# A change to a kernel

A Trainium2 kernel in raw Bass. Each change is traced through the code before it is run; then its result is given, and at the end why.

## The inputs

From the reference program:

~~~python
D_MODEL = 1024
BATCH = 1
SEQ = 512
DEPTH = 1
DEC_BATCH = 8
DEC_SEQ = 4
PAST_LEN = 256
PAGE_SIZE = 128
RET_HEADS = 4
RET_DK = 128
RET_DV = 128
RET_WIDTH = RET_HEADS * RET_DV
RET_CHUNK = 128
MOBA_HEADS = 8
MOBA_DH = 64
MOBA_WIDTH = MOBA_HEADS * MOBA_DH
MOBA_BLOCK = 256
MOBA_TOPK = 3
MOBA_QBLOCK = 128
N_GROUPS = 4
EXPERTS_PER_GROUP = 8
N_EXPERTS = N_GROUPS * EXPERTS_PER_GROUP
EXPERT_TOPK = 2
EXPERT_HIDDEN = 128
ALPHA = (2 * DEPTH) ** 0.25
BETA = (8 * DEPTH) ** -0.25
LN_EPS = 1e-5
W_IN = 4 * RET_WIDTH + 3 * MOBA_WIDTH + 2 * D_MODEL
kernel_name = "hybrid_retention_moba_hmoe_step"
F32 = jnp.float32
~~~

The reference program's inputs, by name, type and shape:

~~~text
x_prompt: float32 [1, 512, 1024]
x_sample: float32 [8, 4, 1024]
cache_k: float32 [1, 20, 128, 8, 64]
cache_v: float32 [1, 20, 128, 8, 64]
state_ret: float32 [1, 8, 4, 128, 128]
page_table: int32 [8, 2]
w_in: float32 [1, 1024, 5632]
b_merge: float32 [1, 2048]
gn_g: float32 [1, 512]
w_br_ret: float32 [1, 512, 1024]
w_br_moba: float32 [1, 512, 1024]
w_out: float32 [1, 1024, 1024]
ln1_g: float32 [1, 1024]
ln1_b: float32 [1, 1024]
w_router_group: float32 [1, 1024, 4]
b_router_group: float32 [1, 4]
w_router_expert: float32 [1, 4, 1024, 8]
b_router_expert: float32 [1, 4, 8]
w_exp_gate: float32 [1, 32, 1024, 128]
w_exp_up: float32 [1, 32, 1024, 128]
w_exp_down: float32 [1, 32, 128, 1024]
ln2_g: float32 [1, 1024]
ln2_b: float32 [1, 1024]
~~~

## The kernel

This version passes the check below. Parts that the changes do not touch are left out, as marked.

~~~python
from contextlib import ExitStack
import numpy as np
import concourse.bass as bass
from concourse import mybir
F32 = mybir.dt.float32
F32R = mybir.dt.float32r
I32 = mybir.dt.int32
U32 = mybir.dt.uint32
ALU = mybir.AluOpType
ACT = mybir.ActivationFunctionType
AX = mybir.AxisListType.X
P = 128
D = 1024
KD = D // P
NP, NS = 512, 32
T = NP + NS
HALF = T // 2
TT = NP // P + 1
SB, SL = 8, 4
PAST, PAGE = 256, 128
NPG = PAST // PAGE
RH, MH, DH = 4, 8, 64
G = 512
NE, NG, EPG = 32, 4, 8
CAP = 64
PAIRS = NE // 2
SLOTS = 11
OVT = (2 * T) // CAP + 1
OVP = (OVT + 1) // 2
COLS = PAIRS + OVP
EVEN = COLS + COLS % 2
EMPTY = 2048
ROWS = 2 * T + COLS
ALPHA = 2.0 ** 0.25
EPS = 1e-5
# ... lines 36 to 45 stand in the diff
CO = {}
_o = 0
for _n, _w in _CW:
    CO[_n] = (_o, _w)
    _o += _w
NCONST = _o
def constants():
    c = np.zeros((P, NCONST), np.float64)
    def put(name, rows, val):
        o, w = CO[name]
        c[:rows, o:o + w] = np.asarray(val, np.float64).reshape(rows, w)
    p = np.arange(P)
    put("ident", P, np.eye(P))
    put("before", P, (p[:, None] < p[None, :]))
    put("ones", P, np.ones((P, P)))
    put("iota", P, np.tile(p, (P, 1)))
    d = np.arange(512)[None, :] - 384 - p[:, None]
    put("dist", P, np.where(d <= 0, d, -BIG))
# ... lines 64 to 70 stand in the diff
    dt = (j[None, :] - j[:, None])
    put("sdecay", NS, np.stack([np.where(same & (dt >= 0), ks * np.exp(g * np.maximum(dt, 0)), 0) for g in lg], 1))
    put("qdec_s", P, np.tile(np.stack([np.exp(g * (j % SL + 1)) for g in lg], 0)[None], (P, 1, 1)))
    put("kdec_s", NS, np.stack([ks * np.exp(g * (SL - 1 - j % SL)) for g in lg], 1))
    put("bcol", P, np.tile((np.arange(SB)[:, None] == j[None, :] // SL)[None], (P, 1, 1)))
    put("brow", P, np.tile(j[:, None] // SL == np.arange(SB)[None, :], (RH, 1)))
    hp = np.arange(4)[None, :, None] * 2 + (p[:, None, None] // DH)
    put("headmask", P, (hp == np.arange(MH)[None, None, :]))
    s_of, h_of, q_of = p // NS, p % NS // SL, p % SL
    slope = np.array(SLOPES)[h_of]
    past = slope[:, None] * (np.arange(PAST)[None, :] - (PAST + q_of)[:, None])
    new = [np.where((j[None, :] // SL == 4 * g + s_of[:, None]) & (q_of[:, None] >= j[None, :] % SL),
                    slope[:, None] * (j[None, :] % SL - q_of[:, None]), -BIG) for g in range(2)]
    put("sbias", P, np.concatenate([new[0], past, new[1]], 1))
    put("own", P, h_of[:, None] == np.arange(MH)[None, :])
    put("fold", P, (s_of * SL + q_of)[:, None] == np.arange(4 * SL)[None, :])
    put("fold2", P, p[:, None] % CAP == np.arange(CAP)[None, :])
    put("i4", P, np.tile(np.arange(NG), (P, 1)))
    put("i8", P, np.tile(np.arange(EPG), (P, 1)))
    put("e64", P, np.tile(CAP * np.arange(NE), (P, 1)))
    tok = p[:, None] + P * np.arange(TT)[None, :]
    put("tokid", P, np.stack([np.where(tok < T, tok + c_ * T - EMPTY, 0) for c_ in range(2)], 1))
    put("valid", P, tok < T)
    put("iv", P, np.tile(np.arange(OVT), (P, 1)))
    put("eps", P, np.full((P, 1), EPS))
# ... lines 96 to 98 left out
        self.eng, self.sem, self.n = eng, sem, 0
# ... lines 100 to 107 left out
def hybrid_step(nc, xT_d, x_d, w_tiles, w_out_d, w_router, b_router, b_merge, gn_g, ln1_g, ln1_b, ln2_g, ln2_b,
# ... lines 109 to 111 left out
    with ExitStack() as ctx:
        def sb(name, shape, dt=F32):
            return ctx.enter_context(nc.sbuf_tensor(name, shape, dt))
        def sem(name):
            return ctx.enter_context(nc.semaphore(name))
        OM, TM = 0, 2560
        XT = TM + 5 * 2560
        FM = XT + KD * T
        RING = 5120
        EW = 3 * D
        ARENA = RING + 8 * EW
        WO = RING
        assert FM + 16 * T <= ARENA and WO + 10 * D <= XT
        def under(pad, tensors):
            with ExitStack() as here:
                if pad:
                    here.enter_context(nc.sbuf_tensor(f"pad_{tensors[0][0]}", [P, pad], F32))
                return [here.enter_context(nc.sbuf_tensor(n, shape, F32R)) for n, shape in tensors]
        w_hi1, w_lo1 = under(0, [("w_hi1", [P, D]), ("w_lo1", [P, D])])
        o_r, = under(FM, [("o_parts", [P, 16, T])])
        M_LO, R_LO, M_HI, R_HI = 0, 4, 8, 12
        m_lo, = under(XT, [("merged_lo", [P, KD, T])])
        wo_early, = under(WO, [("w_out_early", [P, 5, 2, D])])
        arena = sb("arena", [P, ARENA])
        def tile3(base, a, b, rows=P):
            return arena[0:rows, base:base + a * b].rearrange("p (a b) -> p a b", a=a)
# ... lines 138 to 140 left out
        fm = tile3(FM, 16, T)
        rk_t, rv_t, rg_t, mv_t = (tm[:, g] for g in (RK, RV, RG, MV))
        x_tm = tile3(0, TT, D)
        def expert(s):
            if s >= 8:
                return (cst[:, P:P + EW], scratch[:, 2048:2048 + EW],
                        w_ring[:, :, :].rearrange("p a n -> p (a n)")[:, 0:EW])[s - 8]
            at = RING + (s + 5) % 8 * EW
# ... lines 149 to 154 stand in the diff
        work = sb("work", [P, 2 * KD * T])
        def wo_part(k, lo):
            return wo_early[:, k, lo, :] if k < 5 else wo_late[:, k - 5, lo, :]
        def wo_raw(k):
            return arena[:, WO + (2 * k + 1) * D:WO + (2 * k + 2) * D] if k < 5 else work[:, (2 * k - 9) * D:(2 * k - 8) * D]
# ... lines 160 to 162 left out
        xgT = work[:, 2048:4096].rearrange("p (u k t) -> p u k t", u=2, k=KD)
        yo = work[:, 4352:6400].rearrange("p (u n) -> p u n", u=2)
        sg = work[:, 6400:6656].rearrange("p (u n) -> p u n", u=2)
        hid = work[:, 6656:6912].rearrange("p (u n) -> p u n", u=2)
        hidT = work[:, 6912:7168].rearrange("p (u n) -> p u n", u=2)
        picked = arena[:, RING:RING + 8 * D].rearrange("p (t g n) -> p t g n", t=4, g=2)
        dg = work[:, 8192:8704].rearrange("p (g t n) -> p g t n", g=2, t=4)
        w_ring = sb("w_ring", [P, 4, D])
        xg = [work[:, 0:1024], work[:, 1024:2048], w_ring[:, 3, :], work[:, 7168:8192]]
        cst = sb("cst", [P, NCONST])
        wr = sb("wr", [P, KD, NG + NE])
        br = sb("br", [P, NG + NE])
        bm = sb("bm", [P, 16])
        w_hi0, w_lo0 = under(3072, [("w_hi0", [P, D]), ("w_lo0", [P, D])])
        w_hi, w_lo = [w_hi0, w_hi1], [w_lo0, w_lo1]
        scratch = sb("scratch", [P, 5120])
        small = sb("small", [P, 2, 9])
        lg_m = scratch[:, 0:2560].rearrange("p (u n) -> p u n", u=2)
        sd = scratch[:, 2560:3584].rearrange("p (u n) -> p u n", u=2)
        past_st = cst[:, CO["room"][0]:CO["room"][0] + 6 * P].rearrange("p (u c v) -> p u c v", u=2, c=3)
        qbd = scratch[:, 3840:4864].rearrange("p (c q) -> p c q", c=4)
        qds = scratch[:, 4864:4992].rearrange("p (h q) -> p h q", h=RH)
        sds = scratch[:, 4992:5120].rearrange("p (h q) -> p h q", h=RH)
# ... lines 186 to 189 left out
        qm = w_ring[:, 3, 512:1024].rearrange("p (s h q) -> p s h q", s=4, h=RH)
# ... lines 191 to 194 left out
        lg_s = sb("lg_s", [P, NS + PAST])
# ... lines 196 to 198 left out
        gng = arena[:, 2048:2048 + G]
# ... lines 200 to 205 left out
        rtr = work[:, 4096:6400]
        logs = work[:, 6700:6700 + TT * 36].rearrange("p (t n) -> p t n", t=TT)
        nmax, ssum = small[:, 0, 0:8], small[:, 1, 0:8]
        nmax_s, ssum_s = small[:, 0, 8:9], small[:, 1, 8:9]
        gstat = sb("gstat", [P, RH * 4 + 1, 6])
        gmv = sb("gmv", [P, RH * 4 + 1, 2])
        gstd = sb("gstd", [P, RH * 4 + 1])
        lst = sb("lst", [P, 2, 2, 6])
        lmv = sb("lmv", [P, 2, 2])
        lsd = sb("lsd", [P, 2 * TT])
# ... lines 216 to 225 stand in the diff
        pt_i = sb("pt_i", [1, SB * NPG], I32)
        ps = ctx.enter_context(nc.psum_tensor("ps", [P, 8, 512], F32))
        def C(name, rows=P):
            o, w = CO[name]
            return cst[0:rows, o:o + w]
        ident = C("ident")
# ... lines 232 to 236 left out
        s_cst = sem("constants_loaded")
# ... lines 238 to 245 left out
        s_proj = sem("proj_done")
        s_pev = sem("proj_evacuated")
# ... lines 248 to 250 left out
        s_kst = sem("k_stored")
        s_out = sem("outputs_stored")
        s_hi = sem("weights_high_parts")
        s_xs = sem("x_piece_split")
# ... lines 255 to 261 stand in the diff
        s_ohm = sem("moba_high_parts")
        s_olo = sem("branch_low_parts")
        s_spl = sem("gate_and_branch_weights_split")
        s_tile = sem("gate_and_branch_tiles_done")
# ... lines 266 to 307 left out
        s_tri = sem("rank_matrices_ready")
# ... lines 309 to 312 left out
        s_idx = sem("slot_tokens_ready")
# ... lines 314 to 334 left out
        s_yg = [sem(f"rows_loaded{t}") for t in range(TT)]
# ... lines 336 to 407 left out
        def _(sp):
# ... lines 409 to 429 left out
            sp.dma_start(cst[:, P:NCONST], const_d[:, P:NCONST]).then_inc(s_cst, 16)
# ... lines 431 to 446 left out
            sp.dma_start(kp, tm[:, MK, 0:4, :]).then_inc(s_kst, 16)
            sp.dma_start(ks_, tm[0:NS, MK, 4, :]).then_inc(s_kst, 16)
            sp.wait_ge(s_trd, 2 + 20)
            sp.dma_start(vp, tm[:, MV, 0:4, :]).then_inc(s_out, 16)
            sp.dma_start(vs_, tm[0:NS, MV, 4, :]).then_inc(s_out, 16)
# ... lines 452 to 507 left out
            sp.dma_start(x_tm[:, 0:4, :], x_d[0:NP].rearrange("(t p) n -> p t n", p=P)).then_inc(s_x, 16)
            sp.dma_start(x_tm[0:NS, 4, :], x_d[NP:T]).then_inc(s_x, 16)
# ... lines 510 to 513 left out
            def load_parts(s, rows):
                sp.dma_start(expert(s)[:, 0:GU], rows[:, 0:GU]).then_inc(s_e[s], 16)
                sp.dma_start(expert(s)[:, GU:EW], rows[:, GU:EW]).then_inc(s_ed[s], 16)
# ... lines 517 to 520 left out
            for t in range(TT):
                sp.wait_ge(s_x1, t + 1)
                rows = P if t < 4 else NS
                sp.dma_start(x1_d[t * P:t * P + rows], x_tm[0:rows, t, :]).then_inc(s_x1s, 16)
# ... lines 525 to 549 left out
                        sp.dma_start(expert(s), experts_d[bass.ds(e, 1)].rearrange("o p n -> (o p) n")
                                     ).then_inc(s_ovw, 16)
            for u in range(2):
                sp.wait_ge(s_ys[u], 16 * PAIRS // 2)
# ... lines 554 to 566 stand in the diff
            sp.wait_ge(s_finl, 1)
            sp.dma_start(y_sample.rearrange("b l n -> (b l) n"), x_tm[0:NS, 4, :]).then_inc(s_out, 16)
            sp.wait_ge(s_sto, 32)
            sp.wait_ge(s_x1s, 16 * TT)
# ... lines 571 to 574 left out
        def _(pe):
            mm = nc.tensor.matmul
            def tr(out, in_, rows):
                return nc.tensor.transpose(out, in_, ident[0:rows, 0:rows])
# ... lines 579 to 583 left out
            def project_split(b, bank, half, x_hi, x_lo, first=False):
                for k in range(KD):
                    if first and k % (KD // XQ) == 0:
                        pe.wait_ge(s_xs, k // (KD // XQ) + 1)
                    m = split_products(ps[:, bank, 0:HALF], b, k, x_hi, x_lo, k,
                                       slice(half * HALF, (half + 1) * HALF), k == 0, k == KD - 1)
# ... lines 590 to 592 left out
            def group(i, token_major):
                for j in range(4):
                    n = 4 * i + j
                    pe.wait_ge(s_sp, n + 1)
                    pe.wait_ge(s_pev, n + 1)
                    project_split(j % 2, 2 * (j % 2), 0, xa_hi, xa_lo, first=j == 0 and token_major)
                    project_split(j % 2, 2 * (j % 2) + 1, 1, xa_hi, xa_lo).then_inc(s_proj, 1)
# ... lines 600 to 604 left out
            def turn(n, j):
                pe.wait_ge(s_pev, n + 3)
# ... lines 607 to 611 left out
                tr(ps[0:NS, b + 1, 0:P], stage[:, j % 2, NP:T], P).then_inc(s_tr, 1)
# ... lines 613 to 616 left out
            pe.wait_ge(s_pev, 30)
            pe.wait_ge(s_trd, 22)
            pe.wait_ge(s_fmc, 10)
            pe.wait_ge(s_cst, 16)
            def scores(jb):
# ... lines 622 to 625 left out
                if jb[0] == "inner":
                    for h in range(RH):
                        m = mm(ps[0:NS, b, h * NS:(h + 1) * NS], fm[:, 4 * FM_OF[RK] + h, NP:T],
                               fm[:, 4 * FM_OF[RQ] + h, NP:T], start=True, stop=True)
                elif jb[0] == "moba":
                    _, p, u, qb = jb
                    rows = slice(u * DH, (u + 1) * DH)
                    m = mm(ps[:, b, 0:P * (qb + 1)], fm[rows, 4 * FM_OF[MQ] + p, qb * P:(qb + 1) * P],
# ... lines 634 to 640 stand in the diff
                               start=True, stop=True)
                elif jb[0] == "samp":
                    g = jb[1]
                    new, past = new_past(g)
# ... lines 645 to 650 left out
                    for c in range(4):
                        m = mm(ps[:, b, new], qbd[:, c, 4 * g * NS:4 * (g + 1) * NS],
                               fm[:, 4 * FM_OF[MK] + c, NP:T], start=c == 0, stop=c == 3, skip_group_check=True)
                else:
                    _, g, h = jb
                    rows = slice(h * NS, (h + 1) * NS)
# ... lines 657 to 659 left out
                    m = mm(ps[:, b, :], kd4[rows, :], vm[rows, :, :].rearrange("p s v -> p (s v)"),
# ... lines 661 to 847 left out
            pe.wait_ge(s_tri, 1)
            before, ones = earlier[:, 0:P], earlier[:, P:2 * P]
# ... lines 850 to 896 left out
            pe.wait_ge(s_idx, 1)
# ... lines 898 to 928 left out
            for t in range(TT):
                if t == 4:
                    pe.wait_ge(s_cen, 1)
                pe.wait_ge(s_yg[t], 32)
                for half in range(2):
# ... lines 934 to 937 left out
                    for g in range(2):
                        m = mm(ps[g * CAP:(g + 1) * CAP, 2 * t + half, :], dg[:, g, t], picked[:, t, g, cols],
# ... lines 940 to 942 left out
        def _(act):
            A = nc.scalar.activation
# ... lines 945 to 953 left out
            act.sem_inc(s_pev, 2)
            def to_stage(i, copied):
                for j in range(4):
                    n = 4 * i + j
                    act.wait_ge(s_proj, n + 1)
# ... lines 959 to 961 left out
                    A(stage[:, j % 2].rearrange("p (h c) -> p h c", h=2), ps[:, 2 * (j % 2):2 * (j % 2) + 2, 0:HALF],
                      ACT.Identity).then_inc(s_pev, 1)
            with act.Fori(0, 2) as i:
                to_stage(i, True)
            act.wait_ge(s_fmc, 10)
            with act.Fori(2, 5) as i:
                to_stage(i, False)
# ... lines 969 to 980 stand in the diff
                if p == 0:
                    act.wait_ge(s_sp, 27)
                else:
                    act.wait_ge(s_su, used(("moba", p - 1, 1, 3)))
                for u in range(2):
                    m = A(bt[:, u], C("dist"), ACT.Identity, scale=SLOPES[2 * p + u])
                m.then_inc(s_bt, 1)
            def probs(jb):
                act.wait_ge(s_su, used(jb))
                if jb[0] == "moba":
                    _, p, u, qb = jb
                    l, at = logit(u, qb), 4 * u + qb
                    A(l, l, ACT.Exp, bias=nmax[:, at:at + 1], scale=-1.0, accum_out=ssum[:, at:at + 1]).then_inc(s_exp, 1)
                else:
                    A(lg_s[:], lg_s[:], ACT.Exp, bias=nmax_s, scale=-1.0, accum_out=ssum_s).then_inc(s_exp, 1)
            def copy_probs(jb):
                act.wait_ge(s_t, turns_done(jb))
                b = t_bank(T_IDX[jb])
                if jb[0] == "moba":
                    _, p, u, kb = jb
                    if p > 0:
                        act.wait_ge(s_o, done("pv", p - 1))
                    A(probs_t(u, kb), ps[:, b, 0:NP - kb * P], ACT.Identity).then_inc(s_tu, 1)
                else:
                    if jb[1] > 0:
                        act.wait_ge(s_o, done("sampv", 0))
                    A(pt_n[:, 0:2, :].rearrange("p k q -> p (k q)"), ps[:, b, 0:2 * P], ACT.Identity)
                    A(pt_n[0:NS, 2, :], ps[0:NS, b, 2 * P:3 * P], ACT.Identity).then_inc(s_tu, 1)
            biases(0)
            for kind, jb in ORDER:
# ... lines 1011 to 1016 left out
                elif kind == "O" and jb[0] == "pv":
                    act.wait_ge(s_o, O_IDX[jb] + 1)
                    A(o_r[:, M_HI + jb[1], 0:NP], ps[:, o_bank(jb), :], ACT.Identity).then_inc(s_ohm, 1)
                elif kind == "O" and jb == ("sel", 1):
                    act.wait_ge(s_ou, done("sel", 1))
                    act.wait_ge(s_qs, 1)
                    A(o_r[:, M_HI:M_HI + 4, NP:T], oTs, ACT.Identity).then_inc(s_otc, 1)
                elif (kind, jb) == ("N", ("std",)):
                    act.wait_ge(s_gst, 1)
                    A(gstd[:], gmv[:, :, 1], ACT.Sqrt, bias=C("eps")).then_inc(s_gsq, 1)
            def gate_values(m):
# ... lines 1028 to 1032 left out
                A(gate_s[:, n % 2, u].rearrange("p (h c) -> p h c", h=2), ps[:, 2 * u:2 * u + 2, 0:HALF], ACT.Sigmoid,
                  bias=bm[:, 8 * u + n:8 * u + n + 1]).then_inc(s_cgs, 1)
            for t in range(TT):
                act.wait_ge(s_ot, t + 1)
                b = t_bank(nT + t)
                cols = slice(t * P, (t + 1) * P) if t < 4 else slice(NP, T)
                r = P if t < 4 else NS
                A(o_r[:, R_HI:R_HI + 4, cols], ps[:, b, 0:4 * r].rearrange("p (c n) -> p c n", c=4), ACT.Identity
# ... lines 1041 to 1047 stand in the diff
            def merged_high(t, k0=0, k1=KD):
                r = P if t < 4 else NS
                if t >= 2:
                    act.wait_ge(s_y, t - 1)
                A(m_hi[:, t % 2, k0:k1, 0:r], merged[:, k0:k1, t * P:t * P + r], ACT.Identity).then_inc(s_mh, 1)
# ... lines 1053 to 1064 left out
            def std(n, r):
                act.wait_ge(s_var, n + 1)
                A(lsd[0:r, n:n + 1], lmv[0:r, n % 2, 1:2], ACT.Sqrt, bias=C("eps", r)).then_inc(s_std, 1)
            for t in range(TT):
# ... lines 1069 to 1071 left out
                std(t, r)
                act.wait_ge(s_x1t, t + 1)
                act.wait_ge(s_lg, t)
                for q in range(2):
# ... lines 1076 to 1081 stand in the diff
            A(dm, dm, ACT.Exp).then_inc(s_gexp, 1)
            def copy_tokens(n, u):
                act.wait_ge(s_xt, n + 1)
                if not isinstance(n, int):
                    act.wait_ge(s_gu, n)
                for q in range(2):
                    m = A(xgT[:, u, 4 * q:4 * q + 4, :], ps[:, q, :].rearrange("p (c n) -> p c n", c=4), ACT.Identity)
                m.then_inc(s_xc, 1)
            def silu(n, u):
                act.wait_ge(s_gu, n + 2)
                A(sg[:, u], ps[:, 2 + u, 0:P], ACT.Silu).then_inc(s_sl, 1)
            def copy_hidden(n, u):
                act.wait_ge(s_ht, n + 1)
                A(hidT[:, u], ps[:, 2 + u, 2 * P:3 * P], ACT.Identity).then_inc(s_hc, 1)
# ... lines 1096 to 1105 left out
            A(yo[:, 1, 512:1024], ps[:, 7, :], ACT.Identity).then_inc(s_yl, 1)
# ... lines 1107 to 1113 left out
            for t in range(TT):
                std(TT + t, P if t < 4 else NS)
                if t < 4:
                    act.wait_ge(s_cen, t + 1)
                    act.wait_ge(s_rs, t + 1)
                    A(x_tm[:, t, :], x_tm[:, t, :], ACT.Identity, scale=lsd[:, TT + t:TT + t + 1]).then_inc(s_nrm, 1)
        @block.gpsimd
        def _(pool):
            pv = nc.gpsimd
# ... lines 1123 to 1126 left out
            with pool.Fori(0, 2) as i:
                for j in range(4):
                    n = 4 * i + j
                    pool.wait_ge(s_pev, n + 3)
                    pv.tensor_copy(fm[:, bass.ds(n, 1), :].rearrange("p o n -> p (o n)"), stage[:, j % 2]
                                   ).then_inc(s_fmc, 1)
            pool.wait_ge(s_cst, 16)
            pool.wait_ge(s_trd, 2 + 8)
            for h in range(RH):
                k = rk_t[:, 0:4, h * P:(h + 1) * P]
                pv.tensor_tensor(k, k, C("kdec").rearrange("p (h t) -> p h t", h=RH)[:, h, :].unsqueeze(2)
                                 .to_broadcast([P, 4, P]), ALU.mult)
                m = pv.tensor_scalar(rk_t[0:NS, 4, h * P:(h + 1) * P], rk_t[0:NS, 4, h * P:(h + 1) * P],
                                     C("kdec_s", NS)[:, h:h + 1], None, ALU.mult)
# ... lines 1141 to 1143 left out
            pv.tensor_tensor(rg_t[:, 0:4, :], rg_t[:, 0:4, :], gng.unsqueeze(1).to_broadcast([P, 4, G]), ALU.mult)
            pv.tensor_tensor(rg_t[0:NS, 4, :], rg_t[0:NS, 4, :], gng[0:NS], ALU.mult).then_inc(s_rg, 1)
            pool.wait_ge(s_rg, 1)
            pool.wait_ge(s_pev, 30)
            ch.link(pv.tensor_tensor(qds, fm[:, 4 * FM_OF[RQ]:4 * FM_OF[RQ] + 4, NP:T],
                                     C("qdec_s").rearrange("p (h q) -> p h q", h=RH), ALU.mult))
            for c in range(4):
                m = pv.tensor_tensor(qbd[:, c].rearrange("p (s h q) -> p s h q", s=SB, h=MH),
                                     fm[:, 4 * FM_OF[MQ] + c, NP:T].rearrange("p (s q) -> p s q", s=SB)
                                     .unsqueeze(2).to_broadcast([P, SB, MH, SL]),
                                     C("headmask").rearrange("p (c h) -> p c h", c=4)[:, c].unsqueeze(1).unsqueeze(3)
                                     .to_broadcast([P, SB, MH, SL]), ALU.mult)
            m.then_inc(s_qs, 1)
            def mask_samples(g):
                bcol = C("bcol").rearrange("p (b q) -> p b q", b=SB)
                for s in range(4):
                    m = pv.tensor_tensor(qm[:, s], qds, bcol[:, 4 * g + s:4 * g + s + 1, :].to_broadcast([P, RH, NS]),
                                         ALU.mult)
                m.then_inc(s_qm, 1)
                pv.tensor_tensor(vm, rv4.unsqueeze(1).to_broadcast([P, 4, P]),
                                 C("brow")[:, 4 * g:4 * g + 4].unsqueeze(2).to_broadcast([P, 4, P]), ALU.mult
                                 ).then_inc(s_vm, 1)
# ... lines 1166 to 1176 stand in the diff
            pool.wait_ge(s_x1s, 16 * TT)
            pool.wait_ge(s_idx, 1)
            def gather(dst, at, done):
                pv.indirect_dma_start(dst, None, x1_d, bass.IndirectOffsetOnAxis(at.bitcast(U32), 0),
                                      bounds_check=T - 1, oob_is_err=False).then_inc(done, 16)
            def scatter(at, src, done):
                pv.indirect_dma_start(rows_d, bass.IndirectOffsetOnAxis(at.bitcast(U32), 0), src, None,
# ... lines 1184 to 1189 left out
            for n in range(PAIRS + 1):
                if n >= 4:
                    pool.wait_ge(s_xt, n - 3)
                gather(xg[n % 4], idx_i[:, n:n + 1], s_gx[n % 4])
# ... lines 1194 to 1201 left out
            with pool.If(nov > 0):
                with pool.Fori(0, nov) as i:
# ... lines 1204 to 1207 left out
                    pv.tensor_tensor(idle[:], C("eps"), C("eps"), ALU.add).then_inc(s_idle, 1)
# ... lines 1209 to 1211 left out
                    pv.tensor_tensor(idle[:], C("eps"), C("eps"), ALU.add).then_inc(s_idle, 1)
# ... lines 1213 to 1215 left out
                    pv.tensor_tensor(idle[:], C("eps"), C("eps"), ALU.add).then_inc(s_ovd, 1)
            for t in range(TT - 1):
                pool.wait_ge(s_nrm, t + 1)
                pv.tensor_tensor(x_tm[:, t, :], x_tm[:, t, :], ln_b, ALU.add).then_inc(s_fin, 1)
        @block.vector
        def _(dve):
# ... lines 1222 to 1228 left out
            def split_weights(b, j, loaded, split_before, done):
# ... lines 1230 to 1232 left out
                v.tensor_tensor(w_lo[b][:], w_ring[:, j, :], w_hi[b][:].bitcast(F32), ALU.subtract).then_inc(done, 1)
            split_weights(0, 0, 16, 0, s_sp)
            for q in range(XQ):
# ... lines 1236 to 1238 left out
                v.tensor_tensor(xa_lo[:, k, :], xT[:, k, :], xa_hi[:, k, :].bitcast(F32), ALU.subtract
                                ).then_inc(s_xs, 1)
            split_weights(1, 1, 16, 1, s_sp)
            with dve.Fori(0, 5) as i:
                for j in range(4):
                    n = 4 * i + j
                    dve.wait_ge(s_proj, n + 1)
                    split_weights(j % 2, (j + 2) % 4, 16 * (i + (j + 2) // 4 + 1), n + 2, s_sp)
                    dve.wait_ge(s_tr, n + 3)
                    b = 4 + 2 * (j % 2)
                    gi = tm[:, bass.ds(i, 1)].rearrange("p o t n -> p (o t) n")
                    v.tensor_copy(gi[:, 0:4, j * P:(j + 1) * P], ps[:, b, :].rearrange("p (t n) -> p t n", t=4))
                    v.tensor_copy(gi[0:NS, 4, j * P:(j + 1) * P], ps[0:NS, b + 1, 0:P]).then_inc(s_trd, 1)
# ... lines 1252 to 1258 stand in the diff
                bank = s_bank(jb)
                dve.wait_ge(s_s, used(jb))
                if jb[0] == "inner":
                    m = v.tensor_tensor(sds[0:NS], ps[0:NS, bank, 0:RH * NS].rearrange("p (h q) -> p h q", h=RH),
                                        C("sdecay", NS).rearrange("p (h q) -> p h q", h=RH), ALU.mult)
                elif jb[0] == "moba":
                    _, p, u, qb = jb
                    w, at = P * (qb + 1), 4 * u + qb
# ... lines 1267 to 1269 left out
                    m = v.tensor_tensor_reduce(logit(u, qb), ps[:, bank, 0:w], bt[:, u, 512 - w:512], -1.0, BIG,
                                               ALU.add, ALU.min, nmax[:, at:at + 1])
                elif jb[0] == "samp":
# ... lines 1273 to 1275 left out
                    m = v.tensor_tensor_reduce(lg_s[:], ps[:, bank, 0:NS + PAST], C("sbias")[:, NS * g:NS * g + NS + PAST],
                                               -1.0, BIG, ALU.add, ALU.min, nmax_s)
                elif jb[0] == "ret":
# ... lines 1279 to 1281 left out
                    m = v.tensor_tensor(sd[:, h % 2].rearrange("p (c n) -> p c n", c=4),
                                        ps[:, bank, :].rearrange("p (c n) -> p c n", c=4),
                                        C("cmask").rearrange("p (h n) -> p h n", h=RH)[:, h:h + 1, :]
                                        .to_broadcast([P, 4, P]), ALU.mult)
# ... lines 1286 to 1368 left out
            def split_tile(m):
# ... lines 1370 to 1372 left out
                elif m == 1:
                    dve.wait_ge(s_o, done("pv", 3))
# ... lines 1375 to 1389 left out
            for t in range(TT):
# ... lines 1391 to 1393 left out
                if t == 2:
                    dve.wait_ge(s_otc, 1)
                    v.tensor_tensor(o_r[:, M_LO:M_LO + 4, NP:T], oTs, o_r[:, M_HI:M_HI + 4, NP:T].bitcast(F32),
                                    ALU.subtract).then_inc(s_olo, 1)
                    split_tile(2)
                dve.wait_ge(s_otc, t + 2)
                v.tensor_tensor(o_r[:, R_LO:R_LO + 4, cols], ps[:, b, 0:4 * r].rearrange("p (c n) -> p c n", c=4),
                                o_r[:, R_HI:R_HI + 4, cols].bitcast(F32), ALU.subtract).then_inc(s_olo, 1)
            def merge(n):
# ... lines 1403 to 1409 left out
                v.tensor_tensor(tb, g[:, 1], ps[:, 6:8, 0:HALF], ALU.mult).then_inc(s_cbu, 1)
                dve.wait_ge(s_cbu, n + 2)
                v.tensor_tensor(mg, mg, tb, ALU.add).then_inc(s_mg, 1)
            def wo_low(k):
                dve.wait_ge(s_woh, k + 1)
                v.tensor_tensor(wo_part(k, 1), wo_raw(k), wo_part(k, 0).bitcast(F32), ALU.subtract).then_inc(s_wol, 1)
            def merged_low(t, n, k0=0, k1=KD):
# ... lines 1417 to 1419 left out
                v.tensor_tensor(low, merged[:, k0:k1, cols],
                                m_hi[:, t % 2, k0:k1, 0:P if t < 4 else NS].bitcast(F32), ALU.subtract).then_inc(s_ml, 1)
# ... lines 1422 to 1479 left out
            tt_, ts_, tr_ = v.tensor_tensor, v.tensor_scalar, v.tensor_reduce
# ... lines 1481 to 1517 left out
            tt_(dgl, gl, bc(gmax, NG), ALU.subtract).then_inc(s_gexp_i, 1)
# ... lines 1519 to 1525 left out
            tt_(dm, m2, m1, ALU.subtract).then_inc(s_gexp_i, 1)
# ... lines 1527 to 1531 left out
            tt_(sel, s1.rearrange(flat), s2.rearrange(flat), ALU.add).then_inc(s_msk, 1)
# ... lines 1533 to 1538 left out
            tt_(wts[:, 1, :], wts[:, 0, :], dm, ALU.mult).then_inc(s_wt, 1)
# ... lines 1540 to 1546 left out
            L(tt_(over, tot.unsqueeze(2).to_broadcast([P, NE, more]),
                  C("e64")[:, 1:more + 1].unsqueeze(1).to_broadcast([P, NE, more]), ALU.is_gt))
            L(tr_(nov_, over, AX, ALU.add))
            tt_(pos, rank, C("e64").unsqueeze(1).to_broadcast(b32), ALU.add)
            L(v.tensor_tensor_scan(incl, one, nov_, 0.0, ALU.mult, ALU.add))
            L(v.scalar_tensor_tensor(off, incl, float(NE - 1), nov_, ALU.add, ALU.subtract))
            L(v.scalar_tensor_tensor(off, off, float(CAP), C("e64"), ALU.mult, ALU.subtract))
            L(v.scalar_tensor_tensor(ge, rank, float(CAP), off.unsqueeze(1).to_broadcast(b32), ALU.is_ge, ALU.mult))
            L(tt_(pos, pos, ge, ALU.add))
            both = tmp(160, 2, TT * NE)
            at = tmp(1600, 2, TT * NE)
            slf = tmp(1300, 2 * TT)
            L(tt_(at, pos.rearrange("p t e -> p (t e)").unsqueeze(1).to_broadcast([P, 2, TT * NE]), both, ALU.mult))
            L(tr_(slf, at.rearrange("p c (t e) -> p (c t) e", t=TT), AX, ALU.add))
            L(v.tensor_copy(slot_i[:].rearrange("p c t -> p (c t)"), slf))
            lo_i, hi_i = lohi[:, 0], lohi[:, 1]
            ts_(lo_i, slot_i[:], P - 1, None, ALU.bitwise_and)
            L(ts_(hi_i, slot_i[:], 7, None, ALU.logical_shift_right))
            lof, hif = tmp(2230, 2, TT), tmp(2240, 2, TT)
            eq_hi = work[:, 2048:2048 + 2 * TT * EVEN].rearrange("p (n q) -> p n q", n=2 * TT)
            v.tensor_copy(lof, lo_i)
            L(v.tensor_copy(hif, hi_i))
            for c in range(2):
                o = slice(c * TT, (c + 1) * TT)
                v.tensor_tensor(oh_lo[:, o], C("iota").unsqueeze(1).to_broadcast([P, TT, P]),
                                lof[:, c].unsqueeze(2).to_broadcast([P, TT, P]), ALU.is_equal)
                L(v.tensor_tensor(eq_hi[:, o], C("iota")[:, 0:EVEN].unsqueeze(1).to_broadcast([P, TT, EVEN]),
                                  hif[:, c].unsqueeze(2).to_broadcast([P, TT, EVEN]), ALU.is_equal))
                v.tensor_tensor(oh_hi[:, o], eq_hi[:, o],
                                C("tokid")[:, c * TT:(c + 1) * TT].unsqueeze(2).to_broadcast([P, TT, EVEN]),
                                ALU.mult).then_inc(s_oh, 1)
# ... lines 1578 to 1587 stand in the diff
            L(tt_(ev[0:1], i1.unsqueeze(1).to_broadcast([1, OVT, NE]),
                  C("iv", 1).unsqueeze(2).to_broadcast([1, OVT, NE]), ALU.is_le))
            L(tr_(evs[0:1, 0:OVT], ev[0:1], AX, ALU.add))
            L(v.memset(ev_i[:], 0))
            L(ts_(ev_i[0:1, 0:OVT], evs[0:1, 0:OVT], float(NE - 1), None, ALU.min))
            L(ts_(evs[0:1, 32:32 + OVP], C("iota", 1)[:, 0:OVP], 2.0, incl[0:1, NE - 1:NE], ALU.mult, ALU.is_lt))
# ... lines 1594 to 1598 left out
            ts_(scaled_id, ident, ALPHA, None, ALU.mult)
            for c, scale in enumerate((ALPHA, wcol[NS:2 * NS, 2 * TT:2 * TT + 1], wcol[2 * NS:3 * NS, TT - 1:TT])):
                r = slice(c * NS, (c + 1) * NS)
                ts_(stack_s[r], ident[r, r], scale, None, ALU.mult)
            tt_(dg, C("fold2").unsqueeze(1).unsqueeze(2).to_broadcast([P, 2, 4, CAP]),
                wcol[:, 0:2 * TT].rearrange("p (g t) -> p g t", g=2)[:, :, 0:4].unsqueeze(3).to_broadcast([P, 2, 4, CAP]),
# ... lines 1605 to 1630 left out
            with dve.If(nov > 0):
                with dve.Fori(0, nov) as i:
                    dve.wait_ge(s_ovd, i + 1)
                    v.tensor_copy(row_o[:], row_i[:, bass.ds(PAIRS + i, 1)])
                    v.tensor_copy(idx_o[:], idx_i[:, bass.ds(PAIRS + i, 1)]).then_inc(s_ovi, 1)
# ... lines 1636 to 1648 left out
            def centre(t):
# ... lines 1650 to 1652 left out
                for q in range(2):
                    cols = slice(q * 512, (q + 1) * 512)
                    m = v.scalar_tensor_tensor(x_tm[0:r, t, cols], ps[0:r, b + q, :], lmv[0:r, n % 2, 0:1],
                                               ln_g[0:r, cols], ALU.subtract, ALU.mult)
# ... lines 1657 to 1665 left out
            z = x_tm[0:NS, TT - 1, :]
            v.scalar_tensor_tensor(z, z, lsd[0:NS, 2 * TT - 1:2 * TT], ln_b[0:NS], ALU.mult, ALU.add
                                   ).then_inc(s_finl, 1)
def kernel(x_prompt, x_sample, cache_k, cache_v, state_ret, page_table, w_in, b_merge, gn_g, w_br_ret, w_br_moba,
# ... lines 1670 to 1674 left out
        return np.ascontiguousarray(a)
    def tiles(w):
        k, n = w.shape
        return w.reshape(k // P, P, n // P, P).transpose(2, 1, 0, 3).reshape(n // P, P, k)
# ... lines 1679 to 1685 stand in the diff
    both = np.stack([second, branch], 1).reshape(2 * KD, P, D)
    gate_up = np.concatenate([np.asarray(w_exp_gate)[0], np.asarray(w_exp_up)[0]], 2).reshape(NE, KD, P, 2 * P)
    ck = np.asarray(cache_k)[0]
    n_pool = ck.shape[0]
    wrt = np.concatenate([np.asarray(w_router_group)[0],
                          np.asarray(w_router_expert)[0].transpose(1, 0, 2).reshape(D, NE)], 1)
    arrays = {
        "xT": c(x.T.reshape(KD, P, T).transpose(1, 0, 2)),
        "x": c(x),
        "w_tiles": c(np.concatenate([first, both], 0)),
# ... lines 1696 to 1702 left out
        "experts": c(np.concatenate([gate_up.transpose(0, 2, 1, 3).reshape(NE, P, 2 * D), np.asarray(w_exp_down)[0]], 2)),
        "kT_pool": c(ck.reshape(n_pool, PAGE, 4, P).transpose(0, 2, 3, 1)),
        "v_pool": c(np.asarray(cache_v)[0].reshape(n_pool, PAGE, G)),
# ... lines 1706 to 1709 left out
    outs = [(1, NP, D), (SB, SL, D), (1, 1, NP, MH, DH), (1, 1, NP, MH, DH), (1, 1, RH, P, P),
            (1, SB, SL, MH, DH), (1, SB, SL, MH, DH), (1, SB, RH, P, P)]
# ... lines 1712 to 1715 left out
    args.append(nc.dram_tensor("x1_rows", (T, D), F32, kind="Internal").ap())
# ... lines 1717 to 1720 left out
~~~

## The check

Each version is built for the chip and then run in the instruction-level simulator with its race detector on. The run must end, and the outputs must be finite and agree with the reference within bounds. A version can fail by a data race, a semaphore race, a deadlock, NaN or inf, wrong values, a read of memory that it has not written, or a refusal by the build. The simulator fills memory that was never written with NaN and refuses most reads of bytes that still belong to an earlier tile. The race detector takes semaphore waits and drains, with what follows from them, as order. Queue order serves between TensorE's matmuls and transposes, except in the row-tile case below; on another engine it does not order a compute instruction's write after an earlier compute instruction's read, whatever the distance. It also counts as data races, when nothing orders them, two engines on one PSUM bank and 32-partition quadrant, reads included; two matmuls from different row tiles of one tiling mode into one bank and quadrant; and two Pool instructions in which different Q7 cores both read or both write the same 16 partitions, the cores being counted from each operand's start partition. A wait on an engine's compute instruction covers its earlier compute instructions. Most reads of SBUF or PSUM bytes last written under another tensor's name are refused, padding included.

## Change 1, to the kernel above

~~~diff
--- before.py
+++ after.py
@@ -36,10 +36,10 @@
 BIG = 1e30
 SLOPES = [2.0 ** (-8.0 * (h + 1) / MH) for h in range(MH)]
 GAMMAS = [1.0 - 2.0 ** (-5.0 - h) for h in range(RH)]
-MK, RK, RV, RG, MV, MQ, RQ = range(7)
+MK, RK, RV, RG, MV, RQ, MQ = range(7)
 FM_OF = {MK: 0, RK: 1, MQ: 2, RQ: 3}
 _CW = [("ident", P), ("dist", 512),
-       ("cmask", RH * P), ("qdec", RH * P), ("room", 6 * P), ("kdec", RH * 4), ("sdecay", RH * NS), ("qdec_s", RH * NS), ("kdec_s", RH),
+       ("cmask", RH * P), ("qdec", RH * HALF), ("room", 6 * P), ("kdec", RH * 4), ("sdecay", RH * NS), ("qdec_s", RH * NS), ("kdec_s", RH),
        ("bcol", SB * NS), ("brow", SB), ("headmask", 4 * MH), ("sbias", NS + PAST + NS), ("own", MH),
        ("fold", 4 * SL),
        ("before", P), ("ones", P), ("iota", P), ("fold2", CAP), ("i4", NG), ("i8", EPG), ("e64", NE), ("tokid", 2 * TT), ("valid", TT), ("iv", OVT), ("eps", 1)]
@@ -64,7 +64,7 @@
     lg = np.log(np.array(GAMMAS))
     ks = float(P) ** -0.5
     put("cmask", P, np.stack([np.where(p[None, :] >= p[:, None], ks * np.exp(-g * (p[:, None] + 1)), 0) for g in lg], 1))
-    put("qdec", P, np.tile(np.stack([np.exp(g * (p + 1)) for g in lg], 0)[None], (P, 1, 1)))
+    put("qdec", P, np.tile(np.stack([np.exp(g * (np.arange(HALF) % P + 1)) for g in lg], 0)[None], (P, 1, 1)))
     put("kdec", P, np.tile(np.stack([ks * np.exp(g * (P - 1 - p)) for g in lg], 1)[:, :, None], (1, 1, 4)))
     j = np.arange(NS)
     same = (j[:, None] // SL == j[None, :] // SL)
@@ -149,6 +149,7 @@
             return arena[:, at:at + EW]
         xa_hi, xa_lo = under(0, [("xa_hi", [P, KD, T]), ("xa_lo", [P, KD, T])])
         oh_lo, oh_hi = under(0, [("slot_in_pair", [P, 2 * TT, P]), ("pair_of_slot", [P, 2 * TT, EVEN])])
+        earlier, = under(6912, [("earlier", [P, 2 * P])])
         sel_t, = under(4096, [("selected", [P, TT, NE])])
         sel = sel_t[:]
         wo_late, m_hi = under(0, [("w_out_late", [P, 3, 2, D]), ("merged_hi", [P, 2, KD, P])])
@@ -216,10 +217,9 @@
         wts = sb("wts", [P, 2, TT])
         slot_i = sb("slot_i", [P, 2, TT], I32)
         row_f = sb("row_f", [P, COLS])
-        past_f = sb("past_f", [P, COLS])
+        past_f = work[:, 6656:6656 + COLS]
         row_i = sb("row_i", [P, COLS], I32)
         row_o = sb("row_o", [P, 1], I32)
-        earlier = sb("earlier", [P, 2 * P], F32R)
         idx_i = sb("idx_i", [P, COLS], I32)
         idx_o = sb("idx_o", [P, 1], I32)
         ev_i = sb("ev_i", [1, 2 * OVP + 2], I32)
@@ -255,7 +255,6 @@
         s_sp = sem("weights_split")
         s_kdec = sem("retention_keys_scaled")
         s_qs = sem("sample_queries_spread")
-        s_qd = sem("retention_queries_decayed")
         s_qm = sem("sample_queries_masked")
         s_vm = sem("sample_values_masked")
         s_bt = sem("distance_biases_ready")
@@ -554,13 +553,12 @@
             sp.wait_ge(s_ovd, nov + 1)
             for t in range(TT):
                 r = P if t < 4 else NS
-                for c in range(2):
-                    rows = rows_d[c * T + t * P:c * T + t * P + r]
-                    if t < 4:
-                        sp.dma_start(picked[c * CAP:(c + 1) * CAP, t], rows.rearrange("(g p) n -> p g n", g=2)
-                                     ).then_inc(s_yg[t], 16)
-                    else:
-                        sp.dma_start(x_tm[(c + 1) * NS:(c + 2) * NS, t, :], rows).then_inc(s_yg[t], 16)
+                both = rows_d[0:2 * T].rearrange("(c x) n -> c x n", c=2)[:, t * P:t * P + r]
+                if t < 4:
+                    for g in range(2):
+                        sp.dma_start(picked[:, t, g], both[:, g * CAP:(g + 1) * CAP]).then_inc(s_yg[t], 16)
+                else:
+                    sp.dma_start(x_tm[NS:3 * NS, t, :], both).then_inc(s_yg[t], 32)
             for t in range(4):
                 sp.wait_ge(s_fin, t + 1)
                 sp.dma_start(y_prompt[0, t * P:(t + 1) * P, :], x_tm[:, t, :]).then_inc(s_out, 16)
@@ -634,7 +632,6 @@
                            fm[rows, 4 * FM_OF[MK] + p, 0:P * (qb + 1)], start=True, stop=True)
                 elif jb[0] == "ret":
                     h = jb[1]
-                    pe.wait_ge(s_qd, 1)
                     for c in range(4):
                         cols = slice(c * P, (c + 1) * P)
                         m = mm(ps[:, b, cols], fm[:, 4 * FM_OF[RK] + h, cols], fm[:, 4 * FM_OF[RQ] + h, cols],
@@ -969,12 +966,11 @@
             act.wait_ge(s_trd, 2 + 16)
             A(rg_t[:, 0:4, :], rg_t[:, 0:4, :], ACT.Silu)
             A(rg_t[0:NS, 4, :], rg_t[0:NS, 4, :], ACT.Silu).then_inc(s_sig, 1)
-            for g in (MQ, RQ):
-                for j in range(4):
-                    act.wait_ge(s_proj, 4 * g + j + 1)
-                    A(fm[:, 4 * FM_OF[g] + j, :].rearrange("p (h c) -> p h c", h=2),
-                      ps[:, 2 * (j % 2):2 * (j % 2) + 2, 0:HALF], ACT.Identity,
-                      scale=DH ** -0.5 if g == MQ else 1.0).then_inc(s_pev, 1)
+            act.wait_ge(s_pev, 2 + 4 * MQ)
+            for j in range(4):
+                act.wait_ge(s_proj, 4 * MQ + j + 1)
+                A(fm[:, 4 * FM_OF[MQ] + j, :].rearrange("p (h c) -> p h c", h=2),
+                  ps[:, 2 * (j % 2):2 * (j % 2) + 2, 0:HALF], ACT.Identity, scale=DH ** -0.5).then_inc(s_pev, 1)
             act.wait_ge(s_par, 64)
             act.wait_ge(s_cst, 16)
             def biases(p):
@@ -1041,7 +1037,6 @@
                   ).then_inc(s_otc, 1)
                 if t == 0:
                     gate_values(0)
-            A(earlier[:], cst[:, CO["before"][0]:CO["before"][0] + 2 * P], ACT.Identity).then_inc(s_tri, 1)
             def wo_high(k):
                 act.wait_ge(s_wo[k], 16)
                 A(wo_part(k, 0), wo_raw(k), ACT.Identity).then_inc(s_woh, 1)
@@ -1076,6 +1071,7 @@
                     m = A(x1T[:, 4 * q:4 * q + 4, 0:r],
                           ps[:, 4 + q, :].rearrange("p (c n) -> p c n", c=4)[:, :, 0:r], ACT.Identity)
                 m.then_inc(s_x1c, 1)
+            A(earlier[:], cst[:, CO["before"][0]:CO["before"][0] + 2 * P], ACT.Identity).then_inc(s_tri, 1)
             act.wait_ge(s_gexp_i, 1)
             A(dgl, dgl, ACT.Exp).then_inc(s_gexp, 1)
             act.wait_ge(s_gexp_i, 2)
@@ -1166,11 +1162,6 @@
             pool.wait_ge(s_sp, 28)
             pool.wait_ge(s_mv, 16 * 12)
             mask_samples(0)
-            for h in range(RH):
-                q = fm[:, 4 * FM_OF[RQ] + h, 0:NP].rearrange("p (c n) -> p c n", c=4)
-                m = pv.tensor_tensor(q, q, C("qdec").rearrange("p (h n) -> p h n", h=RH)[:, h:h + 1, :]
-                                     .to_broadcast([P, 4, P]), ALU.mult)
-            m.then_inc(s_qd, 1)
             pool.wait_ge(s_o, done("cross", 0))
             pool.wait_ge(s_s, used(("skv", 0, 3)))
             mask_samples(1)
@@ -1252,7 +1243,16 @@
             for n in range(20, 26):
                 dve.wait_ge(s_proj, n + 1)
                 split_weights(n % 2, (n + 2) % 4, 16 * ((n + 2) // 4 + 1), n + 2, s_sp)
-            dve.wait_ge(s_cst, 16)
+                if n < 24:
+                    if n == 20:
+                        dve.wait_ge(s_cst, 16)
+                        dve.wait_ge(s_pev, 2 + 20)
+                    h, b = n - 20, 2 * (n % 2)
+                    q, decay = fm[:, 4 * FM_OF[RQ] + h, :], C("qdec")[:, h * HALF:(h + 1) * HALF]
+                    skip = HALF % P
+                    v.tensor_tensor(q[:, 0:HALF], ps[:, b, 0:HALF], decay, ALU.mult)
+                    v.tensor_tensor(q[:, HALF:NP], ps[:, b + 1, 0:NP - HALF], decay[:, skip:skip + NP - HALF], ALU.mult)
+                    v.tensor_copy(q[:, NP:T], ps[:, b + 1, NP - HALF:HALF]).then_inc(s_pev, 1)
             dve.wait_ge(s_kst, 32)
             dve.wait_ge(s_rg, 1)
             def scores(jb):
@@ -1578,10 +1578,10 @@
             dve.wait_ge(s_ohu, 1)
             held = ps[:, 6, 256:256 + COLS]
             ts_(row_f[:], held, float(EMPTY), None, ALU.add)
-            L(ts_(past_f[:], held, float(T - EMPTY), float(T), ALU.is_ge, ALU.mult))
-            L(tt_(past_f[:], row_f[:], past_f[:], ALU.subtract))
+            L(ts_(past_f, held, float(T - EMPTY), float(T), ALU.is_ge, ALU.mult))
+            L(tt_(past_f, row_f[:], past_f, ALU.subtract))
             L(ts_(past_f[0:1], past_f[0:1], float(T - 1), None, ALU.min))
-            v.tensor_copy(idx_i[:], past_f[:]).then_inc(s_idx, 1)
+            v.tensor_copy(idx_i[:], past_f).then_inc(s_idx, 1)
             L(v.scalar_tensor_tensor(row_f[0:1], C("iota", 1)[:, 0:COLS], float(2 * T), row_f[0:1], ALU.add, ALU.min))
             v.tensor_copy(row_i[:], row_f[:]).then_inc(s_row, 1)
             i1 = incl[0:1]
@@ -1679,7 +1679,7 @@
     x = np.concatenate([np.asarray(x_prompt).reshape(NP, D), np.asarray(x_sample).reshape(NS, D)], 0)
     w = np.asarray(w_in)[0]
     at = dict(zip((RQ, RK, RV, RG, MQ, MK, MV), range(0, 7 * G, G)))
-    order = [w[:, at[g]:at[g] + G] for g in (MK, RK, RV, RG, MV, MQ, RQ)] + [w[:, 7 * G:7 * G + D]]
+    order = [w[:, at[g]:at[g] + G] for g in (MK, RK, RV, RG, MV, RQ, MQ)] + [w[:, 7 * G:7 * G + D]]
     first = tiles(np.concatenate(order, 1))
     second = tiles(w[:, 7 * G + D:])
     branch = np.concatenate([tiles(np.asarray(w_br_ret)[0]), tiles(np.asarray(w_br_moba)[0])], 2)
~~~

### Trace

Step 1. Hunks in order.
- Constants: RQ becomes group 5 and MQ group 6. `qdec` widens from 4·128=512 to 4·272=1088 columns, so every later offset in `cst` moves by 576.
- `earlier` becomes an `under(6912, ...)` alias of `work` words 6912..7168. `past_f` becomes `work[:, 6656:6681]`. Semaphore `s_qd` goes.
- SP tail: row loads into `picked` and `x_tm` are regrouped, on `s_yg[t]`.
- PE: the wait on `s_qd` goes.
- ACT: it evacuates only MQ, after `act.wait_ge(s_pev, 2 + 4 * MQ)`. The `earlier` copy moves behind the x1T loop.
- Pool: the decay of RQ goes.
- DVE: evacuates RQ from banks 0..3 with decay. The `past_f` lines lose `[:]`.
- Host: the weight order follows the new groups.

Step 2. Do the weights match the groups? `order` lists MK, RK, RV, RG, MV, RQ, MQ, the same sequence as `range(7)`. `FM_OF` is keyed by group, so RQ stays in fm slabs 12..15 and MQ in 8..11. Tiles 20..23 are RQ, 24..27 are MQ. Consistent.

Step 3. Decay arithmetic. HALF=272, HALF%128=16. First half: token x takes `exp(g*(x%128+1))` for 0..271. Second half: columns 272..511, 240 wide, take `decay[:, 16:256]`; token 272+i has (272+i)%128=(16+i)%128, which is what that entry holds. Token 512 onward copies `ps[:, b+1, 240:272]`, 32 wide, undecayed, as the sample jobs (`inner`, `qds`) want. The `put` value reshapes to 128×1088. Each `tensor_tensor` has one PSUM operand, and PSUM→SBUF fp32 is legal for VectorE. Values agree.

Step 4. The `s_pev` count. ACT adds 2, then 20 through `to_stage`: 22. DVE at n=20 waits 22, adds four: 26. ACT waits 2+24=26, adds four: 30. Can different increments meet one wait? PE waits n+1: at 21 it wants 22 (ACT only); at 22 it wants 23, which only DVE's n=20 can give, since ACT holds until 26; at 25 it wants 26 (DVE's last); at 26 it wants 27, from ACT alone. The hand-overs are serial, so no semaphore race.

Step 5. Banks. DVE at n=20 reads banks 0,1 after `s_proj` 21, while PE runs tile 21 in 2,3. Tile 22 returns to 0,1 only at `s_pev` 23, which is DVE's evacuation of 20. Tile 24 waits 25, which is the evacuation of 22. ACT reads tile 24 after 26. The three DVE writes carry one increment on the last; a wait on it covers the earlier two. No bank conflict.

Step 6. Does it deadlock? DVE at n=20 splits tile 22 first, then waits for `s_cst` and 22. ACT's tile 19 precedes everything ACT waits on next, and `s_trd` 18 comes from DVE's finished loop. The constants DMA stands on SP before `sp.wait_ge(s_trd, 2 + 20)`; the SP lines before it are left out, but Pool waits on the same load ahead of its kdec work. At n=23 DVE needs PE's tile 23, whose `s_pev` 24 is DVE's own n=21. Tile 27 needs `s_sp` 28 from n=25, which has no evacuation. It progresses.

Step 7. Who relied on `s_qd`? PE's `ret` jobs come after `pe.wait_ge(s_pev, 30)`, and 30 implies all four DVE slabs. Pool's `qds` also waits 30. That count also still covers the `w_hi0`/`w_lo0` alias under scratch 3072..5120, because tile 27's matmuls are then finished. Closed.

Step 8. The constants' new offsets against `expert(8)` = `cst[:, 128:3200]`. The list now puts room at 2240..3008, kdec to 3024, sdecay to 3152, qdec_s to 3280. Before, the same range reached into sbias at 3004..3324. The range therefore covers fewer constants than before. `before` now starts at 3924, clear of it. DVE's qdec reads precede its cmask reads, so any guard for cmask covers them.

Step 9. `earlier` at work 6912..7168. What lives there? `m_hi` follows `wo_late` (6144 words), so it spans 6144..8192; slot 0 holds 6912..7168. ACT writes `earlier` after the loop with `act.wait_ge(s_x1t, t + 1)` up to 5, and x1 of tile 4 comes after PE's output matmuls on `m_hi` of tile 4. `logs` ends at 6880. `x1T` has a hidden place, but it is written while `m_hi` and `w_out_late` are still live for later tiles, so it cannot lie in 0..8192. `hidT` takes the bytes only after `s_ht`, behind PE's rank matmuls. PE reads under the name `earlier`, as last written.

Step 10. `past_f` at 6656..6681. `logs` begins at 6700, `sg` ends at 6656, and `rtr` ends at 6400. The full 128×25 is written from `held` before any read. `hid` overlaps, but it follows the gathers, which wait on `s_idx`, raised by the copy out of `past_f`. Ordered.

Step 11. The tail DMAs. Old: `picked[c*64+p, t, g]` = row c·544+t·128+g·64+p. New: `both[c, g*64+p]` into partition c·64+p: the same row. Samples: partition 32+c·32+p takes c·544+512+p, also unchanged. `s_yg[t]` reaches 16+16, or 32 by one DMA; PE waits 32. For an increment that is a larger multiple of 16, the Trainium skill (DMA: Bandwidth & Descriptors) says the sequencer adds the excess, and the full count still means landed. The source is [2,64,1024] against [128,1024], equal in elements and order; whether the builder demands equal shapes is not shown. Dim 0 alone carries the SBUF partitions, so addressing is right.

Step 12. Space, in bytes. arena 118784, work 34816, w_ring 16384, cst 4450·4=17800, scratch 20480, lg_s 1152, wr+br+bm 1360, small 72, statistics 764, and the listed small integer and weight tensors 532 in all: 212144. The SBUF page gives about 208 KiB = 212992 usable. That leaves about 700 for hidden small tensors such as `idle`. The old printed total was 1180 lower. Moving `earlier` and even the 100-byte `past_f` pays back 1124 of the 2304 added. Not closed, since the allocations between are left out, but nothing printed overflows.

Step 13. Weighing. No race, count or value fault was found. The open risks are the tight space and the differently shaped DMA operands, both met at build. The riskiest new access is ACT's write of `earlier` over `merged_hi`, closed by `act.wait_ge(s_x1t, t + 1)`. The forecast is a pass, with a build refusal as the chief alternative.

Verdict before the run: it passes the check (chance of passing: 77 in 100).

### Result

The version passed the check.

## Why change 1 passed

A near version failed with a semaphore race:

~~~text
SemaphoreRace: Activation (I-4262) increments semaphore 121:proj_evacuated from 26 to 27 and is not ordered after PE (I-1218)'s wait for it >= 26, which can be met by DVE (I-5161) (incremented it to 26) and also by this update: on hardware the wait may pass after either.
~~~

From that version to this one:

~~~diff
--- before.py
+++ after.py
@@ -967,4 +967,5 @@
             A(rg_t[:, 0:4, :], rg_t[:, 0:4, :], ACT.Silu)
             A(rg_t[0:NS, 4, :], rg_t[0:NS, 4, :], ACT.Silu).then_inc(s_sig, 1)
+            act.wait_ge(s_pev, 2 + 4 * MQ)
             for j in range(4):
                 act.wait_ge(s_proj, 4 * MQ + j + 1)
@@ -1246,4 +1247,5 @@
                     if n == 20:
                         dve.wait_ge(s_cst, 16)
+                        dve.wait_ge(s_pev, 2 + 20)
                     h, b = n - 20, 2 * (n % 2)
                     q, decay = fm[:, 4 * FM_OF[RQ] + h, :], C("qdec")[:, h * HALF:(h + 1) * HALF]
~~~

The riskiest point is `s_pev`. In the earlier passing kernel every evacuation increment shown came from ACT, in ACT's program order. This change has DVE evacuate tiles 20..23 between ACT's 0..19 and 24..27. PE's wait for tile n is `s_pev` >= n + 1, which stands for the evacuation of tile n - 2.

Without `act.wait_ge(s_pev, 2 + 4 * MQ)`, ACT needs only `s_proj` 25 to evacuate tile 24. Tile 24's projection needs only `s_pev` 25, so DVE may still be evacuating tile 23. ACT's increment could then supply the 26 that PE's wait for tile 25 takes as tile 23 evacuated, and tile 25 would overwrite banks 2 and 3 while DVE reads them. The near version's message names this: ACT's increment, PE's wait for 26, and DVE's increment to 26. With the wait, ACT increments only after 26.

The second added line, `dve.wait_ge(s_pev, 2 + 20)`, stands at the other hand-over, at 22, from ACT's tile 19 to DVE's tile 20. The message does not name it, and that line alone was not run.

The deciding rule is that an increment which could meet a wait in place of one that the wait counts must be ordered after the wait or after the increments that it counts; the message names the missing order after the wait.

On a chip. No chip run of this version is shown, and a pass in the simulator leaves that open.

The trace in hindsight. The forecast was right. Step 4 decided it: it lists both waits and shows that each threshold is reached by one engine's increment only; step 5 ties that to the banks.

The figures of steps 8 and 12 hold on a recount of the printed widths: `before` starts at 3924, NCONST is 4450, and the printed total of 212144 leaves about 700.

Steps 6, 9 and 12 lean on left-out lines: SP's earlier waits, the place of `x1T` and PE's order, and unseen small tensors. The pass settles, for builder and simulator, the space doubt and the `[2,64,1024]` DMA shape doubt.

To carry over. When a second engine takes over some increments of a semaphore that another engine raised alone, check at each hand-over that a wait keeps the next engine's increment from meeting a threshold meant for the previous engine's last one.
